# A change to a kernel

A Trainium2 kernel in raw Bass. Each change is traced through the code before it is run; then its result is given, and at the end why.

## The inputs

From the reference program:

~~~python
D_MODEL = 1024
BATCH = 1
SEQ = 1024
DEPTH = 1
HEAD_DIM = 64
BLOCK = 128
A_Q_HEADS = 6
A_KV_HEADS = 2
WINDOW = 128
A_WIDTH = A_Q_HEADS * HEAD_DIM
A_KV_WIDTH = A_KV_HEADS * HEAD_DIM
B_HEADS = 4
B_WIDTH = B_HEADS * HEAD_DIM
DECAY_RANK = 64
ICLR_RANK = 64
GATE_RANK = 128
GN_EPS = 64e-5
C_HEADS = 6
C_WIDTH = C_HEADS * HEAD_DIM
MIX_WIDTH = A_WIDTH + B_WIDTH + C_WIDTH
A_COLS = A_WIDTH + 2 * A_KV_WIDTH
B_COLS = 3 * B_WIDTH + DECAY_RANK + ICLR_RANK + GATE_RANK
C_COLS = 3 * C_WIDTH
IN_COLS = A_COLS + B_COLS + C_COLS
NUM_BUCKETS = 32
MAX_EXACT = NUM_BUCKETS // 2
MAX_DISTANCE = 128
N_EXPERTS = 16
N_GROUPS = 4
EXPERTS_PER_GROUP = N_EXPERTS // N_GROUPS
TOP_K = 2
D_FF_EXPERT = 256
LN_EPS = 1e-5
ALPHA = (2 * DEPTH) ** 0.25
BETA_INIT = (8 * DEPTH) ** -0.25
kernel_name = "hybrid_swa_rwkv7_stickbreak_grouped_moe"
_drawn_inputs = setup_inputs
def setup_inputs(seed: int = 0) -> dict:
    key = jax.random.key(seed)
    ks = iter(jax.random.split(key, 40))
    f32 = jnp.float32
    L = DEPTH
    nrm = lambda shape, s: jax.random.normal(next(ks), shape, f32) * s
    uni = lambda shape, lo, hi: jax.random.uniform(next(ks), shape, f32, lo, hi)
    return {
        "x": nrm((BATCH, SEQ, D_MODEL), 1.0),
        "ln0_g": 1.0 + nrm((D_MODEL,), 0.02),
        "ln0_b": nrm((D_MODEL,), 0.02),
        "w_in": nrm((L, D_MODEL, IN_COLS), D_MODEL ** -0.5),
        "w_out": nrm((L, MIX_WIDTH, D_MODEL), MIX_WIDTH ** -0.5 * BETA_INIT),
        "sinks": nrm((L, A_Q_HEADS), 0.5),
        "rel_bias": nrm((NUM_BUCKETS, A_Q_HEADS), 0.5),
        "shift_mu": uni((L, B_COLS), 0.0, 1.0),
        "decay_w0": uni((L, B_WIDTH), -6.0, -1.0),
        "decay_up": nrm((L, DECAY_RANK, B_WIDTH), 0.5 * DECAY_RANK ** -0.5),
        "iclr_a0": nrm((L, B_WIDTH), 0.1),
        "iclr_up": nrm((L, ICLR_RANK, B_WIDTH), ICLR_RANK ** -0.5),
        "gate_up": nrm((L, GATE_RANK, B_WIDTH), GATE_RANK ** -0.5),
        "k_k": 0.85 + nrm((L, B_WIDTH), 0.05),
        "k_a": 1.0 + nrm((L, B_WIDTH), 0.05),
        "r_k": nrm((L, B_HEADS, HEAD_DIM), 0.1),
        "lnx_g": 1.0 + nrm((L, B_WIDTH), 0.02),
        "lnx_b": nrm((L, B_WIDTH), 0.02),
        "ln1_g": 1.0 + nrm((L, D_MODEL), 0.02),
        "ln1_b": nrm((L, D_MODEL), 0.02),
        "router_w": nrm((D_MODEL, N_EXPERTS), D_MODEL ** -0.5),
        "router_bias": nrm((N_EXPERTS,), 0.01),
        "w_gate": nrm((L, N_EXPERTS, D_MODEL, D_FF_EXPERT), D_MODEL ** -0.5),
        "w_up": nrm((L, N_EXPERTS, D_MODEL, D_FF_EXPERT), D_MODEL ** -0.5),
        "w_down": nrm((L, N_EXPERTS, D_FF_EXPERT, D_MODEL), D_FF_EXPERT ** -0.5 * BETA_INIT),
        "ln2_g": 1.0 + nrm((L, D_MODEL), 0.02),
        "ln2_b": nrm((L, D_MODEL), 0.02),
    }
def setup_inputs(seed=0):
    import zlib
    import numpy as np
    out = dict(_drawn_inputs(seed))
    spreads = {}
    factors = {'sinks': 8.0,
     'decay_up': 3.05,
     'iclr_a0': 2.899,
     'lnx_g': 4.725,
     'lnx_b': 4.782,
     'ln2_g': 2.802,
     'ln2_b': 2.803}
    for name, (base, spread) in spreads.items():
        noise = np.random.default_rng([zlib.crc32(name.encode()), seed]).standard_normal(out[name].shape)
        drawn = base * np.exp(spread * noise) if base else spread * noise
        out[name] = __import__('jax').numpy.asarray(drawn.astype(out[name].dtype))
    for name, factor in factors.items():
        out[name] = (out[name] * factor).astype(out[name].dtype)
    return out
~~~

## The kernel

This version passes the check below. Parts that the changes do not touch are left out, as marked.

~~~python
from contextlib import ExitStack
import numpy as np
import concourse.bass as bass
from concourse import mybir
F32 = mybir.dt.float32
I32 = mybir.dt.int32
F32R = mybir.dt.float32r
U32 = mybir.dt.uint32
ALU = mybir.AluOpType
ACT = mybir.ActivationFunctionType
AX = mybir.AxisListType.X
P = 128
T = 1024
D = 1024
NT, ND = T // P, D // P
HALF = 512
HD = 64
CH = 64
# ... lines 19 to 31 left out
PC = {}
# ... lines 33 to 63 left out
    return np.concatenate([hot, outside], axis=1)
CONST = {}
# ... lines 66 to 76 left out
    return np.concatenate(out, axis=1).astype(np.int32)
N_LEVELS = 5
class Memory:
    def __init__(self, nc, start, end=229344):
        self.nc, self.at, self.end = nc, start, end
    def put(self, name, shape, dtype=F32):
        t = self.nc.alloc_sbuf_tensor_at(name, shape, dtype, offset=self.at)
        size = 4 * int(np.prod(shape[1:]))
        self.at += -(-size // 32) * 32
        assert self.at <= self.end, (name, self.at)
        return t
def bcast(ap, *dims):
    return bass.AP(ap.tensor, ap.offset, [list(ap.ap[0])] + [list(d) for d in dims])
def normalise_input(nc, ctx, x, ln_rows, w_cm, C, params, x_sb, hT, H, mem):
    sem = lambda n: ctx.enter_context(nc.semaphore(n))
    gb = H["gb"]
    stats = mem.put("ln0_stats", [P, NT, 12])
# ... lines 94 to 100 stand in the diff
    xn_done, rows_in, w_in = H["xn_done"], H["rows_in"], H["w_in"]
    const_sb, const_d, par_sb, par_d, mask_sb, mask_d = params
    with ExitStack() as inner:
        bank = [inner.enter_context(nc.psum_tensor(f"xT{d}", [P, HALF], F32)) for d in range(ND)]
        with nc.Block() as block:
# ... lines 106 to 112 stand in the diff
            def _(act):
                act.dma_start(const_sb[:], const_d).then_inc(const_in, 16)
                act.dma_start(par_sb[:], par_d).then_inc(const_in, 16)
                act.dma_start(mask_sb[:], mask_d).then_inc(const_in, 16)
                for k in range(2):
                    act.dma_start(gb[:, k, :], ln_rows[k:k + 1, :].to_broadcast([P, D])).then_inc(rows_in, 16)
# ... lines 119 to 126 left out
                                       bias=C("ln0_b", d), scale=C("ln0_g", d)).then_inc(hT_done, 1)
            @block.vector
# ... lines 129 to 135 stand in the diff
                        dve.wait_ge(stat, 2 * i + 2)
                        dve.bn_aggr(mv[:, i, :], stats[:, i, :]).then_inc(aggr, 1)
# ... lines 138 to 140 left out
                    for i in range(4 * half, 4 * half + 4):
                        dve.tensor_scalar(x_sb[:, i, :], x_sb[:, i, :], mv[:, i, 0:1], rstd[:, i:i + 1],
                                          ALU.subtract, ALU.mult).then_inc(xn_done, 1)
# ... lines 144 to 159 left out
def project(nc, ctx, w_cm, w_v, up_d, gate_d, qk_dram, h_dram, C, hT, pm, v_tok, R, H, mem):
    sem = lambda n: ctx.enter_context(nc.semaphore(n))
    AR, bt, bh, kh, gT, PT, bonus = (R[n] for n in ("AR", "bt", "bh", "kh", "g", "PT", "bonus"))
    wv_sb = R["wv"]
    w_ring, hb, gb, x_sb = H["w_ring"], H["hb"], H["gb"], H["x_sb"]
# ... lines 165 to 169 left out
    aT = mem.put("iclr", [P, 2, T])
# ... lines 171 to 177 left out
    w_in = H["w_in"]
# ... lines 179 to 183 left out
    stored = [sem("qk_stored0"), sem("qk_stored1")]
# ... lines 185 to 417 left out
def rwkv(nc, ctx, qk_dram, qk, qk_in, C, masks, pm, R, mixT, mem):
    sem = lambda n: ctx.enter_context(nc.semaphore(n))
# ... lines 420 to 426 left out
    X = mem.put("inverse", [P, 2, 4, P])
# ... lines 428 to 434 left out
    z_done, s_done, y_done, y_out = sem("z_done"), sem("s_done"), sem("y_done"), sem("y_out")
# ... lines 436 to 438 left out
        at = kind * 256 + ar * P
# ... lines 440 to 561 left out
                def step(name, st, i):
                    n = i // 2
                    B = bank[3 * st:3 * st + 3]
                    done = kept_act[st]
                    act.wait_ge(made[st], upto(MADE, n, "turn" if name in ("a_tok", "bh_tok") else name))
                    if name == "a_tok":
                        act.copy(XR[:, i, :, 0, :], B[0][:, 0:256].rearrange("p (h d) -> p h d", h=4)).then_inc(done, 1)
                    elif name == "bh_tok":
                        act.copy(bh_tok[:, i, :], B[0][:, 256:512]).then_inc(done, 1)
                    elif name[0] == "X":
                        act.copy(X[:, st, :, :], cols4(B[0][:])).then_inc(done, 1)
                    elif name[0] == "T":
                        act.copy(Tm[:, st, :, :], cols4(B[1][:])).then_inc(done, 1)
                    else:
                        act.copy(GU[:, st, :, :, :].rearrange("p a h d -> p h a d"),
                                 B[1][:].rearrange("p (h a d) -> p h a d", h=4, a=2)).then_inc(done, 1)
# ... lines 578 to 589 left out
                def step(name, st, i):
                    n = i // 2
                    B = bank[3 * st:3 * st + 3]
                    done = kept_dve[st]
                    was_made = lambda x: dve.wait_ge(made[st], upto(MADE, n, x))
                    own = lambda x: dve.wait_ge(done, upto(KEPT_DVE, n, x))
                    if name == "kh_tok":
                        was_made("turn")
                        dve.tensor_copy(kh_tok[:, i, :], B[1][:, 0:256]).then_inc(done, 1)
                    elif name == "v_tok":
                        dve.tensor_copy(v_tok[:, i, :], B[1][:, 256:512]).then_inc(done, 1)
                    elif name == "AV":
                        was_made("AV")
                        dve.tensor_copy(XR[:, i, :, 1, :],
                                        B[1][:, 0:256].rearrange("p (h d) -> p h d", h=4)).then_inc(done, 1)
                    elif name[0] == "A":
                        was_made(name)
                        if name == "A0" and i >= 2:
                            dve.wait_ge(y_done, i - 1)
                        dve.tensor_tensor(Am[:, st, int(name[1]), :], B[int(name[1]) % 3][:], C("chunk_mask"),
                                          ALU.mult).then_inc(done, 1)
                    elif name == "level0":
                        own("A3")
                        dve.tensor_tensor(XT[:, st, :, :], Am[:, st, :, 256:256 + P],
                                          bcast(C("level0"), [0, 4], [1, P]), ALU.mult).then_inc(done, 1)
                    elif name == "XT0":
                        own("level0")
                        dve.tensor_tensor(XT[:, st, :, :], XT[:, st, :, :], bcast(C("ident"), [0, 4], [1, P]),
                                          ALU.add).then_inc(done, 1)
                    elif name[0] == "Y":
                        was_made(name)
                        level = int(name[1]) - 1
                        dve.copy_predicated(XT[:, st, :, :], bcast(masks[:, level * P:(level + 1) * P], [0, 4], [1, P]),
                                            cols4(B[2][:])).then_inc(done, 1)
                    elif name == "RT":
                        was_made("RT")
                        dve.tensor_tensor(RT[:, st, :, :], B[2][:, 0:256].rearrange("p (g t) -> p g t", g=2),
                                          AR[:, :, i, 1, :], ALU.add).then_inc(done, 1)
                    else:
                        was_made("MT")
                        q = int(name[2])
                        cc, g = q // 2, q % 2
                        dve.scalar_tensor_tensor(MT[:, st, q, :], C("ident"), PT[:, g, 2 * i + cc:2 * i + cc + 1],
                                                 B[cc][:, g * P:(g + 1) * P], ALU.mult, ALU.add).then_inc(done, 1)
# ... lines 634 to 641 left out
UNITS = [(h, qg, kb) for h in range(6) for qg in range(2) for kb in range(4 * qg + 3, -1, -1)]
GN_FIRST, GN_EVERY, GN_LAGS = 6, 12, 8
def attend(nc, ctx, w_out_d, w_out, w_out_in, qk_dram, toep_dram, rel_d, hot_d, sinks_d, C, masks, v_tok, mixT, R, qk, qk_in, mem, upper):
    sem = lambda n: ctx.enter_context(nc.semaphore(n))
# ... lines 646 to 649 left out
    sp = mem.put("softplus", [P, ring, HALF])
# ... lines 651 to 660 left out
    late = Memory(nc, start, late_end)
# ... lines 662 to 679 left out
    first = [kb == 4 * qg + 3 for _, qg, kb in UNITS]
# ... lines 681 to 689 left out
        g, half = v // 2, v % 2
# ... lines 691 to 693 left out
    with ExitStack() as inner:
        gb = inner.enter_context(nc.psum_tensor("norm_bank", [P, HALF], F32))
# ... lines 696 to 879 left out
    with ExitStack() as inner:
# ... lines 881 to 883 left out
        blocks = lambda n: (1,) if n == 0 else (0, 1)
        keys = [slice(P, 256) if n == 0 else slice(0, 256) for n in range(NT)]
        with nc.Block() as block:
# ... lines 887 to 953 left out
            def _(dve):
                def row(n, j):
                    return st[:, n % 2, j, 0:6]
# ... lines 957 to 972 left out
                def normalise(n):
# ... lines 974 to 977 left out
                    dve.reciprocal(row(n, 5), row(n, 4)).then_inc(stat2, 1)
# ... lines 979 to 984 left out
                for n in range(NT + 1):
# ... lines 986 to 989 left out
                    if n:
                        dve.wait_ge(o_made, n)
                        dve.tensor_copy(mixT[:, 0:3, (n - 1) * P:n * P],
                                        ob[:, 0:3 * P].rearrange("p (j q) -> p j q", j=3)).then_inc(o_kept, 1)
# ... lines 994 to 1008 stand in the diff
def routing_constants():
    c = np.zeros((1, N_ROUTE), np.float32)
    c[0, 0:16] = np.arange(16)
# ... lines 1012 to 1040 stand in the diff
                                        offset=r_at + 4 * TOP_K * NT * SLOT_BLOCKS)
    big = lambda n: mem.put(n, [P, NT, 16])
    score, sel, selm, t16, oh1, oh2, both, base, rank = (
        big(n) for n in ("score", "sel", "sel_in_group", "t16", "first_choice", "second_choice", "both", "base", "rank"))
    n_e = mem.put("n_e", [P, 16])
    hi = mem.put("hi", [P, NT, 4, 2])
# ... lines 1047 to 1053 stand in the diff
    par_in = sem("route_in")
    m_made, resid, ln_stat, ln_aggr, ln_std, ln_rstd, xn = (sem(f"ln1_{n}") for n in (
        "m", "resid", "stat", "aggr", "std", "rstd", "xn"))
    xT_made, xT_kept, r_made, h1_mul, h1_done = (sem(n) for n in ("rt_xT_made", "rt_xT_kept", "rt_made", "h1_mul", "h1_done"))
    h1_out, ids_done, ids_summed = sem("h1_out"), sem("ids_done"), sem("ids_summed")
    scored, routed, counted, ranked = sem("scored"), sem("routed"), sem("counted"), sem("ranked")
    with ExitStack() as inner:
        mb = [inner.enter_context(nc.psum_tensor(f"m{b}", [P, HALF], F32)) for b in range(4)]
        xb = [inner.enter_context(nc.psum_tensor(f"rx{b}", [P, HALF], F32)) for b in range(2)]
        rbk = inner.enter_context(nc.psum_tensor("router_bank", [P, HALF], F32))
        cb = inner.enter_context(nc.psum_tensor("count_bank", [P, HALF], F32))
        with nc.Block() as block:
            @block.sync
            def _(sp):
                def load_h(i):
                    sp.dma_start(hb[:, i % 2, :], h_dram[i * P:(i + 1) * P, :]).then_inc(h_in[i % 2], 16)
                for i in range(2):
                    load_h(i)
                for k in range(4):
                    sp.dma_start(rows[:, k, :], rows4[k:k + 1, :].to_broadcast([P, D])).then_inc(par_in, 16)
                sp.dma_start(rw[:].rearrange("p k e -> p (k e)"), rw_d).then_inc(par_in, 16)
                sp.dma_start(rb[:], rb_d.to_broadcast([P, 16])).then_inc(par_in, 16)
                sp.dma_start(rc[:], route_d.to_broadcast([P, N_ROUTE])).then_inc(par_in, 16)
                for i in range(2, NT):
                    sp.wait_ge(resid, 2 * (i - 1))
                    load_h(i)
                    sp.wait_ge(h1_done, i - 1)
                    sp.dma_start(h1_dram[(i - 2) * P:(i - 1) * P, :], h1[:, i - 2, :]).then_inc(h1_out, 16)
# ... lines 1082 to 1089 stand in the diff
                def mix(i, between=None):
                    for half in range(2):
                        if half and between is not None:
# ... lines 1093 to 1100 left out
                def turn(i):
# ... lines 1102 to 1156 left out
            def _(dve):
# ... lines 1158 to 1186 left out
                for name in ROUTE_STEPS:
# ... lines 1188 to 1215 left out
                        ins = dve.tensor_tensor(t16[:], bcast(row("group16"), [0, NT], [1, 16]), per_token(gbest), ALU.is_equal)
# ... lines 1217 to 1262 left out
                        ins = dve.tensor_tensor_scan(ends, C("ones")[:, 0:16], blocks, 0.0, ALU.mult, ALU.add)
# ... lines 1264 to 1271 left out
                    elif name in ("sum1", "sum2"):
                        ins = dve.tensor_reduce(m1 if name == "sum1" else m2, t16[:], AX, ALU.add)
                    elif name in ("int1", "int2"):
# ... lines 1275 to 1288 stand in the diff
                        ins = dve.tensor_copy(plan[:], plan_f[0:1, :])
                    elif name == "ids_f":
                        dve.wait_ge(ids_done, 2 * TOP_K)
                        ins = dve.tensor_copy(ids_f[:], ids[:])
# ... lines 1293 to 1301 left out
                    elif name == "in_block":
                        dve.wait_ge(h1_mul, NT)
                        dve.wait_ge(xT_made, NT)
                        ins = dve.tensor_tensor(in_block[:], bcast(row("blocks"), [0, TOP_K * NT], [1, SLOT_BLOCKS]),
                                                bcast(flat(where[:, 0, :, :]), [1, TOP_K * NT], [0, SLOT_BLOCKS]), ALU.is_equal)
# ... lines 1307 to 1313 left out
                        ins = dve.tensor_copy(K["ids"][:, :, 0], summed[:, :, 0])
                    elif name == "slot_ids1":
                        ins = dve.tensor_scalar(K["ids"][:, :, 1], summed[:, :, 1], float(SPARE_ROW), None, ALU.add)
                    ins.then_inc(routed, 1)
                    n += 1
ROUTE_STEPS = ["sel", "hi", "lo", "top", "hi_min", "lo_max", "second", "gsum", "gmax", "g_is", "g_cand", "g_index",
               "in_group", "outside", "selm", "max1", "is1", "cand1", "index1", "hot1",
               "without1", "max2", "is2", "cand2", "index2", "hot2", "both", "s1", "w1", "s2", "w2", "wsum",
               "wrec", "gate1", "gate2", "base0", "base1", "base2", "base3", "base4", "base5", "base6", "base7",
               "base8", "rank", "edges", "blocks", "ends", "starts", "start_slots", "slot", "slot1", "sum1", "int1",
# ... lines 1324 to 1365 stand in the diff
        ab = inner.enter_context(nc.psum_tensor("act_bank", [P, HALF], F32))
        yb = [inner.enter_context(nc.psum_tensor(f"y_bank{b}", [P, HALF], F32)) for b in range(4)]
        with nc.Block() as block:
            @block.sync
# ... lines 1370 to 1385 stand in the diff
            @block.gpsimd
            def _(pool):
                def gather(s, b, uses):
                    wait(pool, xT_made, s - 1)
                    wait(pool, x_in[b], 16 * uses)
                    pool.tensor_copy(idx_x[:, b, :], idx[:, bass.ds(s, 1), :].rearrange("p o two -> p (o two)")).then_inc(idx_x_made, 1)
                    pool.wait_ge(idx_x_made, s + 1)
                    pool.tensor_tensor(turn[:], C("ones")[:, 0:1], C("ones")[:, 0:1], ALU.add)
                    pool.indirect_dma_start(xg[:, b, :], None, h1_dram,
                                            bass.IndirectOffsetOnAxis(ap=idx_x[:, b, 0:1], axis=0)).then_inc(x_in[b], 16)
                def scatter(s, b, uses):
                    wait(pool, y_out[b], 16 * uses)
                    pool.tensor_copy(idx_y[:, b, :], idx[:, bass.ds(s, 1), :].rearrange("p o two -> p (o two)")).then_inc(idx_y_made, 1)
                    pool.wait_ge(idx_y_made, s + 1)
# ... lines 1400 to 1562 stand in the diff
    R = 3
    yg = mem.put("y_rows", [P, R, TOP_K, D])
    f = mem.put("sum", [P, R, D])
    o = mem.put("normed", [P, R, D])
# ... lines 1567 to 1574 left out
    with nc.Block() as block:
        @block.sync
        def _(sp):
            def load(i):
                if i >= R:
                    sp.wait_ge(y2_done, i - R + 1)
                for k in range(TOP_K):
                    sp.dma_start(yg[:, i % R, k, :], y_dram[k * T + i * P:k * T + (i + 1) * P, :]
                                 ).then_inc(y_in[i % R], 16)
# ... lines 1584 to 1594 left out
        def _(act):
            def first(i):
# ... lines 1597 to 1645 left out
def hybrid_decoder(nc, d, out, dbg=None, stop=None):
    h_dram = nc.dram_tensor("h_scratch", [T, D], F32).ap()
    toep_dram = nc.dram_tensor("toeplitz_scratch", [6, P, N_TOEPLITZ], F32).ap()
    h1_dram = nc.dram_tensor("h1_scratch", [T, D], F32).ap()
    y_dram = nc.dram_tensor("y_scratch", [SPARE_ROW + 1, D], F32).ap()
    qk_dram = nc.dram_tensor("qk_scratch", [N_CM - N_B, P, T], F32).ap()
    with ExitStack() as ctx:
# ... lines 1653 to 1656 left out
        def C(name, k=0, n=None):
            if name in CONST:
                at, width = CONST[name]
                return const_sb[:, at:at + width]
            at = PC[name][0] + k
            return par_sb[:, at:at + (n or 1)]
# ... lines 1663 to 1673 left out
        zone = keep.at
        hT = keep.put("hT", [P, ND, T])
        mixT = nc.alloc_sbuf_tensor_at("mixT", [P, ND, T], F32, offset=zone)
        work = keep.at
# ... lines 1678 to 1681 left out
        w_out = nc.alloc_sbuf_tensor_at("w_out", [P, ND, D], F32, offset=work)
        w_out_in = ctx.enter_context(nc.semaphore("w_out_in"))
        qk = nc.alloc_sbuf_tensor_at("qk_ahead", [P, 2, 2, T], F32, offset=spent)
        qk_in = [ctx.enter_context(nc.semaphore(f"qk_in{b}")) for b in range(2)]
        ar_at = spent + 4 * N_B * T
        H = {"x_sb": pm, "w_ring": nc.alloc_sbuf_tensor_at("w_ring", [P, 2, ND * P], F32, offset=work),
             "hb": nc.alloc_sbuf_tensor_at("h_rows", [P, 2, D], F32, offset=ar_at),
             "gb": nc.alloc_sbuf_tensor_at("ln0_rows", [P, 2, D], F32, offset=ar_at + 8 * D)}
        for name in ("xn_done", "rows_in"):
            H[name] = ctx.enter_context(nc.semaphore(name))
        H["w_in"] = [ctx.enter_context(nc.semaphore(f"w_in{b}")) for b in range(2)]
        after_ring = work + 8 * ND * P
        late = Memory(nc, early, zone)
        K = {"h1": late.put("h1", [P, NT, D]), "rows": late.put("ln_rows", [P, 4, D]),
# ... lines 1696 to 1705 stand in the diff
                nc, ctx, d["x"], d["ln_rows"], d["w_cm"], C,
                (const_sb, d["consts"], par_sb, d["params"], mask_sb, d["masks"]), pm, hT, H, Memory(nc, after_ring)),
            "project": lambda: project(nc, ctx, d["w_cm"], d["w_v"], d["up"], d["gate_up"], qk_dram, h_dram, C, hT,
                                       pm, v_tok, R, H, Memory(nc, after_ring)),
            "rwkv": lambda: rwkv(nc, ctx, qk_dram, qk, qk_in, C, mask_sb, pm, R, mixT, Memory(nc, work)),
            "attend": lambda: attend(nc, ctx, d["w_out"], w_out, w_out_in, qk_dram, toep_dram, d["rel_bias"], d["bucket_hot"], d["sinks"], C, mask_sb,
# ... lines 1712 to 1720 stand in the diff
            stage()
            if stop == name:
                break
        if dbg is not None:
            dbg(nc, ctx, dict(hT=hT, pm=pm, ob=mixT[:, 3:5, :], v_tok=v_tok, mixT=mixT, par_sb=par_sb, h_dram=h_dram, qk_dram=qk_dram, h1_dram=h1_dram, **R, **K), out)
def lay_out(v):
# ... lines 1727 to 1734 left out
    for g in range(2):
        for kind in range(3):
            at = 256 * kind + P * g
# ... lines 1738 to 1745 left out
    w_out = np.concatenate([o[HD * (j + 3 * e):HD * (j + 3 * e + 1)] for j in range(3) for e in range(2)] + [o[384:]])
# ... lines 1747 to 1783 left out
~~~

## The check

Each version is built for the chip and then run in the instruction-level simulator with its race detector on. The run must end, and the outputs must be finite and agree with the reference within bounds. A version can fail by a data race, a semaphore race, a deadlock, NaN or inf, wrong values, a read of memory that it has not written, or a refusal by the build. The simulator fills memory that was never written with NaN and refuses most reads of bytes that still belong to an earlier tile.

## Change 1, to the kernel above

~~~diff
--- before.py
+++ after.py
@@ -94,7 +94,7 @@
     mv = mem.put("ln0_mv", [P, NT, 2])
     std = mem.put("ln0_std", [P, NT])
     rstd = mem.put("ln0_rstd", [P, NT])
-    x_in = [sem(f"x_in{i}") for i in range(NT)]
+    x_in = [sem(f"x_in{i}") for i in range(NT // 2)]
     const_in = sem("const_in")
     stat, aggr, std_done, rstd_done = sem("ln0_stat"), sem("ln0_aggr"), sem("ln0_std"), sem("ln0_rstd")
     xT_done, hT_done = sem("xT_done"), sem("hT_done")
@@ -106,7 +106,7 @@
             @block.sync
             def _(sp):
                 for i in range(NT):
-                    sp.dma_start(x_sb[:, i, :], x[i * P:(i + 1) * P, :]).then_inc(x_in[i], 16)
+                    sp.dma_start(x_sb[:, i, :], x[i * P:(i + 1) * P, :]).then_inc(x_in[i // 2], 16)
                 for t in range(2):
                     sp.dma_start(H["w_ring"][:, t, :], w_cm[t]).then_inc(w_in[t], 16)
             @block.scalar
@@ -129,7 +129,7 @@
             def _(dve):
                 for half in range(2):
                     for i in range(4 * half, 4 * half + 4):
-                        dve.wait_ge(x_in[i], 16)
+                        dve.wait_ge(x_in[i // 2], 32)
                         for k in range(2):
                             dve.bn_stats(stats[:, i, 6 * k:6 * k + 6],
                                          x_sb[:, i, k * HALF:(k + 1) * HALF]).then_inc(stat, 1)
@@ -994,15 +994,16 @@
 N_EXPERTS, N_GROUPS, PER_GROUP, TOP_K, FF = 16, 4, 4, 2, 256
 MAX_BLOCKS = TOP_K * T // P + N_EXPERTS - 1 + 1
 MIN_BLOCKS = TOP_K * T // P
-PLAN_ENDS = MAX_BLOCKS + 1
+PLANNED = MAX_BLOCKS + 1
+PLAN_ENDS = PLANNED + 1
 PLAN = PLAN_ENDS + N_EXPERTS
-EXPERTS_AT = 108672
+EXPERTS_AT = 105600
 W_COLS = 2 * ND * FF + 2 * D
 N_WBUF = 3
 SPARE_ROW = TOP_K * T
-SLOT_BLOCKS = MAX_BLOCKS + 1
+SLOT_BLOCKS = MAX_BLOCKS + 2
 BIG = 1e30
-ROUTE = {"iota16": (0, 16), "group16": (16, 16), "iota4": (32, 4), "edges": (36, 8), "blocks": (48, 33),
+ROUTE = {"iota16": (0, 16), "group16": (16, 16), "iota4": (32, 4), "edges": (36, 8), "blocks": (48, 34),
          "iota16_far": (84, 16), "iota4_far": (100, 4), "places": (104, P)}
 N_ROUTE = 104 + P
 FAR = 100.0
@@ -1012,29 +1013,29 @@
     c[0, 16:32] = np.arange(16) // PER_GROUP
     c[0, 32:36] = np.arange(4)
     c[0, 36:44] = np.arange(8) * P
-    c[0, 48:81] = np.arange(33)
+    c[0, 48:82] = np.arange(34)
     c[0, 84:100] = np.arange(16) + FAR
     c[0, 100:104] = np.arange(4) + FAR
     c[0, 104:] = np.arange(P)
     return c
-def mix_and_route(nc, ctx, wgu_d, wd_d, h_dram, h1_dram, rows4, rw_d, rb_d, route_d, C, mixT, w_out, w_out_in, K, mem):
+def mix_and_route(nc, ctx, wgu_d, wd_d, h_dram, h1_dram, rows4, rw_d, rb_d, route_d, C, mixT, w_out, w_out_in, K, mem, upper):
     sem = lambda n: ctx.enter_context(nc.semaphore(n))
     h1, rows, gates, slots, plan = K["h1"], K["rows"], K["gates"], K["slots"], K["plan"]
     hb_at = mem.at
     hb = mem.put("h_in", [P, 2, D])
     r_at = mem.at
     r = mem.put("residual", [P, 2, D])
-    xT = mem.put("h1_T", [P, ND, P])
+    xT = upper.put("h1_T", [P, ND, P])
     rw = mem.put("router_w", [P, ND, 16])
     rb = mem.put("router_bias", [P, 16])
-    rc = mem.put("route_consts", [P, N_ROUTE])
+    rc = upper.put("route_consts", [P, N_ROUTE])
     stats = mem.put("ln1_stats", [P, 12])
     mv = mem.put("ln1_mv", [P, NT, 2])
     std = mem.put("ln1_std", [P, NT, 2])
     ids = mem.put("token_ids", [P, TOP_K, NT, 2], I32)
-    ids_f = mem.put("ids_f", [P, TOP_K, NT, 2])
-    where_i = mem.put("where_i", [P, 2, TOP_K, NT], I32)
-    where = mem.put("where", [P, 2, TOP_K, NT])
+    ids_f = upper.put("ids_f", [P, TOP_K, NT, 2])
+    where_i = upper.put("where_i", [P, 2, TOP_K, NT], I32)
+    where = upper.put("where", [P, 2, TOP_K, NT])
     at_place = nc.alloc_sbuf_tensor_at("at_place", [P, TOP_K * NT, P], F32, offset=hb_at)
     in_block = nc.alloc_sbuf_tensor_at("in_block", [P, TOP_K * NT, SLOT_BLOCKS], F32, offset=r_at)
     block_ids = nc.alloc_sbuf_tensor_at("block_ids", [P, TOP_K * NT, SLOT_BLOCKS, 2], F32,
@@ -1047,7 +1048,7 @@
     lo = mem.put("lo", [P, NT, 4, 2])
     g4 = mem.put("g4", [P, 3, NT, 4])
     t8 = mem.put("t8", [P, 6, NT])
-    cmp_ = mem.put("block_compare", [P, 32, 16])
+    cmp_ = upper.put("block_compare", [P, PLANNED, 16])
     e16 = mem.put("e16", [P, 4, 16])
     plan_f = mem.put("plan_f", [P, PLAN])
     h_in = [sem("h_in0"), sem("h_in1")]
@@ -1082,8 +1083,7 @@
                 for i in range(NT - 2, NT):
                     sp.wait_ge(h1_done, i + 1)
                     sp.dma_start(h1_dram[i * P:(i + 1) * P, :], h1[:, i, :]).then_inc(h1_out, 16)
-                for e in range(2):
-                    load_expert(sp, e, K, wgu_d, wd_d)
+                load_expert(sp, 0, K, wgu_d, wd_d)
                 sp.wait_ge(h1_out, 16 * NT)
             @block.tensor
             def _(pe):
@@ -1275,14 +1275,14 @@
                         k = int(name[3]) - 1
                         ins = dve.tensor_copy(slots[:, k, :], (m1, m2)[k])
                     elif name == "ended":
-                        ins = dve.tensor_tensor(cmp_[:], bcast(row("blocks")[:, 0:32], [1, 32], [0, 16]),
-                                                bcast(ends, [0, 32], [1, 16]), ALU.is_ge)
+                        ins = dve.tensor_tensor(cmp_[:], bcast(row("blocks")[:, 0:PLANNED], [1, PLANNED], [0, 16]),
+                                                bcast(ends, [0, PLANNED], [1, 16]), ALU.is_ge)
                     elif name == "expert":
-                        ins = dve.tensor_reduce(plan_f[:, 0:32], cmp_[:], AX, ALU.add)
+                        ins = dve.tensor_reduce(plan_f[:, 0:PLANNED], cmp_[:], AX, ALU.add)
                     elif name == "expert_max":
-                        ins = dve.tensor_scalar(plan_f[:, 0:32], plan_f[:, 0:32], float(N_EXPERTS - 1), None, ALU.min)
+                        ins = dve.tensor_scalar(plan_f[:, 0:PLANNED], plan_f[:, 0:PLANNED], float(N_EXPERTS - 1), None, ALU.min)
                     elif name == "total":
-                        ins = dve.tensor_scalar(plan_f[:, MAX_BLOCKS:MAX_BLOCKS + 1], ends[:, 15:16], float(-MIN_BLOCKS), None, ALU.add)
+                        ins = dve.tensor_scalar(plan_f[:, PLANNED:PLANNED + 1], ends[:, 15:16], float(-MIN_BLOCKS), None, ALU.add)
                     elif name == "plan_ends":
                         ins = dve.tensor_copy(plan_f[:, PLAN_ENDS:PLAN], ends)
                     elif name == "plan":
@@ -1324,42 +1324,50 @@
                "slot2", "sum2", "int2", "ids_f", "block", "place", "where", "in_block", "block_ids0", "block_ids1", "at_place",
                "ended", "expert", "expert_max", "total", "plan_ends", "plan", "slot_ids0", "slot_ids1"]
 ROUTED = {name: k + 1 for k, name in enumerate(ROUTE_STEPS)}
-def weight_buffer(e):
-    return 2 * e % N_WBUF
 def load_expert(eng, e, K, wgu_d, wd_d):
-    w = weight_buffer(e)
+    w = e % N_WBUF
     n = 2 * ND * FF
     eng.dma_start(K["experts"][:, w, 0:n], wgu_d[e, :, :]).then_inc(K["experts_in"][w], 16)
     eng.dma_start(K["experts"][:, w, n:n + 2 * D], wd_d[e, :, :]).then_inc(K["experts_in"][w], 16)
-def experts(nc, ctx, h1_dram, y_dram, wgu_d, wd_d, out, C, K, mem):
+def experts(nc, ctx, h1_dram, y_dram, wgu_d, wd_d, out, C, K, mem, upper):
     sem = lambda n: ctx.enter_context(nc.semaphore(n))
-    h1, rows, gates, slots, plan = K["h1"], K["rows"], K["gates"], K["slots"], K["plan"]
-    W = K["experts"]
-    WG = W[:, :, 0:2 * ND * FF].rearrange("p w (k f) -> p w k f", k=ND)
-    WD = W[:, :, 2 * ND * FF:2 * ND * FF + 2 * D].rearrange("p w (k f) -> p w k f", k=2)
-    w_in = K["experts_in"]
-    idx = K["ids"]
+    h1, rows, plan, idx, W, w_in = (K[n] for n in ("h1", "rows", "plan", "ids", "experts", "experts_in"))
+    GROUP = ND * FF
     idx_x = mem.put("gather_ids", [P, 2, 2], I32)
     idx_y = mem.put("scatter_ids", [P, 2, 2], I32)
     turn = mem.put("turn", [P, 1])
     xg = mem.put("slot_rows", [P, 2, D])
-    xT = mem.put("slot_rows_T", [P, ND, P])
+    x_hi, x_lo = (mem.put(f"slot_rows_T_{n}", [P, ND, P], F32R) for n in ("hi", "lo"))
     sg = mem.put("silu_gate", [P, FF])
     ac = mem.put("act", [P, FF])
-    aT = mem.put("act_T", [P, 2, P])
+    a_hi, a_lo = (mem.put(f"act_T_{n}", [P, 2, P], F32R) for n in ("hi", "lo"))
     y = mem.put("slot_out", [P, 2, D])
-    w_ready, stored = sem("weights_ready"), sem("blocks_stored")
+    w_hi, w_lo = (upper.put(f"weights_{n}", [P, W_COLS], F32R) for n in ("hi", "lo"))
+    w_ready, split_done = sem("weights_ready"), sem("blocks_split")
+    hi_made = [sem(f"weights_hi{group}") for group in range(3)]
+    lo_made = sem("weights_lo")
     x_in, y_out = ([sem(f"{n}{b}") for b in range(2)] for n in ("xg_in", "y_out"))
     idx_x_made, idx_y_made = sem("idx_x_made"), sem("idx_y_made")
-    gu_made, xT_made, d_made, aT_made = sem("gu_made"), sem("xg_T_made"), sem("down_made"), sem("act_T_made")
-    xT_act, xT_dve, silu_done, act_done, aT_kept = (sem(n) for n in ("xT_kept_act", "xT_kept_dve", "silu_done", "act_done", "act_T_kept"))
+    half_made, gu_made, xT_made, d_made, aT_made = sem("gu_half_made"), sem("gu_made"), sem("xg_T_made"), sem("down_made"), sem("act_T_made")
+    x_hi_made, x_lo_made, silu_done, act_done, a_made = (sem(n) for n in ("x_hi_made", "x_lo_made", "silu_done", "act_done", "act_T_kept"))
     y_act, y_dve = sem("y_kept_act"), sem("y_kept_dve")
-    trips = lambda eng: eng.snap((eng.value_load(plan[0:1, MAX_BLOCKS:MAX_BLOCKS + 1], min_val=0,
-                                                 max_val=MAX_BLOCKS - MIN_BLOCKS) + 1) // 2 + MIN_BLOCKS // 2,
-                                 min_val=MIN_BLOCKS // 2, max_val=MAX_BLOCKS // 2)
+    def trips(eng):
+        more = eng.value_load(plan[0:1, PLANNED:PLANNED + 1], min_val=0, max_val=MAX_BLOCKS - MIN_BLOCKS)
+        return eng.snap((more + 1) // 2 + MIN_BLOCKS // 2, min_val=MIN_BLOCKS // 2, max_val=MAX_BLOCKS // 2)
     def wait(eng, s, value):
         if not isinstance(value, int) or value > 0:
             eng.wait_ge(s, value)
+    def expert(eng, s):
+        return eng.value_load(plan[0:1, bass.ds(s, 1)], min_val=0, max_val=N_EXPERTS - 1)
+    def raw(eng, e, at, n):
+        w = eng.snap(e % N_WBUF, min_val=0, max_val=N_WBUF - 1)
+        return W[:, bass.ds(w, 1), at:at + n].rearrange("p o c -> p (o c)")
+    def run(eng, step, n):
+        for s in range(4):
+            step(s, s % 2, s // 2)
+        with eng.Fori(2, n) as q:
+            for b in range(2):
+                step(2 * q + b, b, q)
     with ExitStack() as inner:
         gub = inner.enter_context(nc.psum_tensor("gu_bank", [P, HALF], F32))
         xb = [inner.enter_context(nc.psum_tensor(f"xg_bank{b}", [P, HALF], F32)) for b in range(2)]
@@ -1370,16 +1378,17 @@
             def _(sp):
                 load = lambda e: load_expert(sp, e, K, wgu_d, wd_d)
                 def signal(e):
-                    sp.wait_ge(w_in[weight_buffer(e)], 32 * (e // N_WBUF + 1))
+                    sp.wait_ge(w_in[e % N_WBUF], 32 * (e // N_WBUF + 1))
                     sp.nop().then_inc(w_ready, 1)
+                signal(0)
                 for b in range(2):
                     sp.wait_ge(x_in[b], 16)
+                load(1)
                 load(2)
-                signal(0)
                 for e in range(N_WBUF, N_EXPERTS):
                     signal(e - N_WBUF + 1)
                     at = PLAN_ENDS + e - N_WBUF
-                    sp.wait_ge(stored, sp.value_load(plan[0:1, at:at + 1], min_val=0, max_val=MAX_BLOCKS) + 1)
+                    sp.wait_ge(split_done, sp.value_load(plan[0:1, at:at + 1], min_val=0, max_val=MAX_BLOCKS) + 1)
                     load(e)
                 for e in range(N_EXPERTS - N_WBUF + 1, N_EXPERTS):
                     signal(e)
@@ -1400,163 +1409,158 @@
                     pool.wait_ge(y_act, s + 1)
                     pool.wait_ge(y_dve, s + 1)
                     wait(pool, y_out[1 - b], 16 * (uses + b))
-                    pool.tensor_tensor(turn[:], C("ones")[:, 0:1], C("ones")[:, 0:1], ALU.add).then_inc(stored, 1)
+                    pool.tensor_tensor(turn[:], C("ones")[:, 0:1], C("ones")[:, 0:1], ALU.add)
                     pool.indirect_dma_start(y_dram, bass.IndirectOffsetOnAxis(ap=idx_y[:, b, 1:2], axis=0),
                                             y[:, b, :], None).then_inc(y_out[b], 16)
-                pool.memset(turn[:], 0).then_inc(stored, 1)
-                n = trips(pool)
+                def step(s, b, q):
+                    gather(s + 2, b, q + 1)
+                    if not isinstance(s, int) or s >= 2:
+                        scatter(s - 2, b, q - 1)
+                    pool.wait_ge(hi_made[2], s + 1)
+                    pool.wait_ge(lo_made, 2 * (s + 1))
+                    e = expert(pool, s)
+                    pool.tensor_tensor(w_lo[:, 2 * GROUP:], raw(pool, e, 2 * GROUP, 2 * D), w_hi[:, 2 * GROUP:].bitcast(F32),
+                                       ALU.subtract).then_inc(split_done, 1)
+                pool.memset(turn[:], 0).then_inc(split_done, 1)
                 gather(0, 0, 0)
                 gather(1, 1, 0)
-                gather(2, 0, 1)
-                def trip(q):
-                    gather(2 * q + 1, 1, q)
-                    scatter(2 * q - 2, 0, q - 1)
-                    gather(2 * q + 2, 0, q + 1)
-                    scatter(2 * q - 1, 1, q - 1)
-                trip(1)
-                with pool.Fori(2, n) as q:
-                    trip(q)
-                scatter(2 * n - 2, 0, n - 1)
-                scatter(2 * n - 1, 1, n - 1)
+                n = trips(pool)
+                run(pool, step, n)
+                for b in range(2):
+                    scatter(2 * n - 2 + b, b, n - 1)
                 for b in range(2):
                     pool.wait_ge(y_out[b], 16 * n)
+                    pool.wait_ge(x_in[b], 16 * (n + 1))
             @block.tensor
             def _(pe):
-                def weights_of(s):
-                    e = pe.value_load(plan[0:1, bass.ds(s, 1)], min_val=0, max_val=N_EXPERTS - 1)
-                    pe.wait_ge(w_ready, e + 1)
-                    return pe.snap((e * 2) % N_WBUF, min_val=0, max_val=N_WBUF - 1)
-                def gate_up(q, b):
-                    s = 2 * q + b
-                    w = weights_of(s)
-                    pe.wait_ge(xT_act, s + 1)
-                    pe.wait_ge(xT_dve, s + 1)
+                def gate_up(s):
+                    pe.wait_ge(x_hi_made, s + 1)
+                    pe.wait_ge(x_lo_made, s + 1)
                     wait(pe, act_done, s)
-                    for k in range(ND):
-                        mm = pe.matmul(gub[:], xT[:, k, :], WG[:, bass.ds(w, 1), k, :].rearrange("p o f -> p (o f)"), start=k == 0, stop=k == ND - 1)
-                    mm.then_inc(gu_made, 1)
-                def turn_x(q, b):
-                    s = 2 * q + b
+                    for half in range(2):
+                        pe.wait_ge(hi_made[half], s + 1)
+                        pe.wait_ge(lo_made, 2 * s + half + 1)
+                        for k in range(half * ND // 2, (half + 1) * ND // 2):
+                            for x, w in ((x_hi, w_hi), (x_hi, w_lo), (x_lo, w_hi)):
+                                mm = pe.matmul(gub[:], x[:, k, :], w[:, k * HALF:(k + 1) * HALF],
+                                               start=k == 0 and w is w_hi and x is x_hi, stop=k == ND - 1 and x is x_lo)
+                        mm.then_inc(gu_made if half else half_made, 1)
+                def turn_x(s, b, q):
                     pe.wait_ge(x_in[b], 16 * (q + 1))
-                    wait(pe, xT_act, s)
-                    wait(pe, xT_dve, s)
+                    wait(pe, x_hi_made, s)
+                    wait(pe, x_lo_made, s)
                     for k in range(ND):
                         mm = pe.transpose(xb[k // 4][:, (k % 4) * P:(k % 4 + 1) * P], xg[:, b, k * P:(k + 1) * P], C("ident"))
                     mm.then_inc(xT_made, 1)
-                def down(q, b):
-                    s = 2 * q + b
-                    w = weights_of(s)
-                    pe.wait_ge(aT_kept, s + 1)
+                def down(s, b):
+                    pe.wait_ge(hi_made[2], s + 1)
+                    pe.wait_ge(split_done, s + 2)
+                    pe.wait_ge(a_made, 2 * (s + 1))
                     wait(pe, y_act, s - 1)
                     wait(pe, y_dve, s - 1)
                     for half in range(2):
                         for k in range(2):
-                            mm = pe.matmul(yb[2 * b + half][:], aT[:, k, :], WD[:, bass.ds(w, 1), k, half * HALF:(half + 1) * HALF].rearrange("p o f -> p (o f)"),
-                                           start=k == 0, stop=k == 1)
+                            at = 2 * GROUP + k * D + half * HALF
+                            for a, w in ((a_hi, w_hi), (a_hi, w_lo), (a_lo, w_hi)):
+                                mm = pe.matmul(yb[2 * b + half][:], a[:, k, :], w[:, at:at + HALF],
+                                               start=k == 0 and w is w_hi and a is a_hi, stop=k == 1 and a is a_lo)
                     mm.then_inc(d_made, 1)
-                def turn_act(q, b):
-                    s = 2 * q + b
+                def turn_act(s):
                     pe.wait_ge(act_done, s + 1)
-                    wait(pe, aT_kept, s)
+                    wait(pe, a_made, 2 * s)
                     for k in range(2):
                         mm = pe.transpose(ab[:, k * P:(k + 1) * P], ac[:, k * P:(k + 1) * P], C("ident"))
                     mm.then_inc(aT_made, 1)
+                def step(s, b, q):
+                    gate_up(s)
+                    turn_x(s + 1, 1 - b, q + b)
+                    if not isinstance(s, int) or s:
+                        down(s - 1, 1 - b)
+                    turn_act(s)
                 n = trips(pe)
-                turn_x(0, 0)
-                gate_up(0, 0)
-                turn_x(0, 1)
-                turn_act(0, 0)
-                gate_up(0, 1)
-                turn_x(1, 0)
-                down(0, 0)
-                turn_act(0, 1)
-                def trip(q):
-                    gate_up(q, 0)
-                    turn_x(q, 1)
-                    down(q - 1, 1)
-                    turn_act(q, 0)
-                    gate_up(q, 1)
-                    turn_x(q + 1, 0)
-                    down(q, 0)
-                    turn_act(q, 1)
-                trip(1)
-                with pe.Fori(2, n) as q:
-                    trip(q)
-                down(n - 1, 1)
+                turn_x(0, 0, 0)
+                run(pe, step, n)
+                down(2 * n - 1, 1)
             @block.scalar
             def _(act):
-                def keep_xT(s):
+                def high(s, group, e):
+                    at, n = group * GROUP, GROUP if group < 2 else 2 * D
+                    act.wait_ge(w_ready, e + 1)
+                    if group < 2:
+                        wait(act, (half_made, gu_made)[group], s)
+                    else:
+                        wait(act, d_made, s)
+                    act.copy(w_hi[:, at:at + n], raw(act, e, at, n)).then_inc(hi_made[group], 1)
+                def x_high(s):
                     act.wait_ge(xT_made, s + 1)
                     wait(act, gu_made, s)
-                    act.copy(xT[:, 0:4, :].rearrange("p k t -> p (k t)"), xb[0][:]).then_inc(xT_act, 1)
-                def silu(s):
+                    for b in range(2):
+                        ins = act.copy(x_hi[:, 4 * b:4 * b + 4, :].rearrange("p k t -> p (k t)"), xb[b][:])
+                    ins.then_inc(x_hi_made, 1)
+                def keep_y(s, b, q):
+                    act.wait_ge(d_made, s + 1)
+                    wait(act, y_out[b], 16 * q)
+                    act.copy(y[:, b, 0:HALF], yb[2 * b][:]).then_inc(y_act, 1)
+                def step(s, b, q):
+                    e = expert(act, s + 1)
+                    high(s + 1, 0, e)
                     act.wait_ge(gu_made, s + 1)
                     wait(act, act_done, s)
                     act.activation(sg[:], gub[:, 0:FF], ACT.Silu).then_inc(silu_done, 1)
-                def keep_y(q, b):
-                    s = 2 * q + b
-                    act.wait_ge(d_made, s + 1)
-                    wait(act, y_out[b], 16 * q)
-                    act.copy(y[:, b, 0:HALF], yb[2 * b][:]).then_inc(y_act, 1)
+                    x_high(s + 1)
+                    high(s + 1, 1, e)
+                    if not isinstance(s, int) or s:
+                        keep_y(s - 1, 1 - b, q - 1 + b)
+                    high(s, 2, expert(act, s))
                 n = trips(act)
-                keep_xT(0)
-                silu(0)
-                keep_xT(1)
-                silu(1)
-                keep_xT(2)
-                keep_y(0, 0)
-                def trip(q):
-                    silu(2 * q)
-                    keep_xT(2 * q + 1)
-                    keep_y(q - 1, 1)
-                    silu(2 * q + 1)
-                    keep_xT(2 * q + 2)
-                    keep_y(q, 0)
-                trip(1)
-                with act.Fori(2, n) as q:
-                    trip(q)
-                keep_y(n - 1, 1)
+                x_high(0)
+                e = expert(act, 0)
+                high(0, 0, e)
+                high(0, 1, e)
+                run(act, step, n)
+                keep_y(2 * n - 1, 1, n - 1)
             @block.vector
             def _(dve):
-                def keep_xT(s):
-                    dve.wait_ge(xT_made, s + 1)
-                    wait(dve, gu_made, s)
-                    dve.tensor_copy(xT[:, 4:8, :].rearrange("p k t -> p (k t)"), xb[1][:]).then_inc(xT_dve, 1)
-                def act_mul(s):
+                def low(s, group, e):
+                    at = group * GROUP
+                    dve.wait_ge(hi_made[group], s + 1)
+                    dve.tensor_tensor(w_lo[:, at:at + GROUP], raw(dve, e, at, GROUP), w_hi[:, at:at + GROUP].bitcast(F32),
+                                      ALU.subtract).then_inc(lo_made, 1)
+                def x_low(s):
+                    dve.wait_ge(x_hi_made, s + 1)
+                    for b in range(2):
+                        part = slice(4 * b, 4 * b + 4)
+                        ins = dve.tensor_tensor(x_lo[:, part, :].rearrange("p k t -> p (k t)"), xb[b][:],
+                                                x_hi[:, part, :].rearrange("p k t -> p (k t)").bitcast(F32), ALU.subtract)
+                    ins.then_inc(x_lo_made, 1)
+                def keep_y(s, b, q):
+                    dve.wait_ge(d_made, s + 1)
+                    wait(dve, y_out[b], 16 * q)
+                    dve.tensor_copy(y[:, b, HALF:], yb[2 * b + 1][:]).then_inc(y_dve, 1)
+                def step(s, b, q):
+                    e = expert(dve, s + 1)
+                    low(s + 1, 0, e)
                     dve.wait_ge(silu_done, s + 1)
                     wait(dve, aT_made, s)
                     dve.tensor_tensor(ac[:], sg[:], gub[:, FF:2 * FF], ALU.mult).then_inc(act_done, 1)
-                def keep_aT(s):
+                    x_low(s + 1)
+                    low(s + 1, 1, e)
+                    if not isinstance(s, int) or s:
+                        keep_y(s - 1, 1 - b, q - 1 + b)
                     dve.wait_ge(aT_made, s + 1)
                     wait(dve, d_made, s)
-                    dve.tensor_copy(aT[:].rearrange("p k t -> p (k t)"), ab[:, 0:2 * P]).then_inc(aT_kept, 1)
-                def keep_y(q, b):
-                    s = 2 * q + b
-                    dve.wait_ge(d_made, s + 1)
-                    wait(dve, y_out[b], 16 * q)
-                    dve.tensor_copy(y[:, b, HALF:], yb[2 * b + 1][:]).then_inc(y_dve, 1)
+                    turned = ab[:, 0:2 * P]
+                    dve.tensor_copy(a_hi[:].rearrange("p k t -> p (k t)"), turned).then_inc(a_made, 1)
+                    dve.wait_ge(a_made, 2 * s + 1)
+                    dve.tensor_tensor(a_lo[:].rearrange("p k t -> p (k t)"), turned,
+                                      a_hi[:].rearrange("p k t -> p (k t)").bitcast(F32), ALU.subtract).then_inc(a_made, 1)
                 n = trips(dve)
-                keep_xT(0)
-                act_mul(0)
-                keep_xT(1)
-                keep_aT(0)
-                act_mul(1)
-                keep_xT(2)
-                keep_y(0, 0)
-                keep_aT(1)
-                def trip(q):
-                    act_mul(2 * q)
-                    keep_xT(2 * q + 1)
-                    keep_y(q - 1, 1)
-                    keep_aT(2 * q)
-                    act_mul(2 * q + 1)
-                    keep_xT(2 * q + 2)
-                    keep_y(q, 0)
-                    keep_aT(2 * q + 1)
-                trip(1)
-                with dve.Fori(2, n) as q:
-                    trip(q)
-                keep_y(n - 1, 1)
+                x_low(0)
+                e = expert(dve, 0)
+                low(0, 0, e)
+                low(0, 1, e)
+                run(dve, step, n)
+                keep_y(2 * n - 1, 1, n - 1)
 def combine(nc, ctx, y_dram, out, K, mem):
     sem = lambda n: ctx.enter_context(nc.semaphore(n))
     h1, rows, gates = K["h1"], K["rows"], K["gates"]
@@ -1696,10 +1700,8 @@
              "gates": late.put("gates", [P, 2, NT]), "slots": late.put("slots", [P, 2, NT], I32),
              "plan": late.put("plan", [1, PLAN], I32), "ids": late.put("slot_ids", [P, SLOT_BLOCKS, 2], I32)}
         first = EXPERTS_AT
-        step = (work + 4 * ND * D - first) // 8 * 4
-        assert late.at < first and first + 4 * W_COLS <= zone and first + 2 * step + 4 * W_COLS <= 229344
-        K["experts"] = bass.AP(nc.alloc_sbuf_tensor_at("expert_weights", [P, (2 * step) // 4 + W_COLS], F32, offset=first), 0,
-                               [[(2 * step) // 4 + W_COLS, P], [step // 4, N_WBUF], [1, W_COLS]])
+        assert late.at < first and first + 4 * W_COLS <= zone
+        K["experts"] = nc.alloc_sbuf_tensor_at("expert_weights", [P, N_WBUF, W_COLS], F32, offset=first)
         K["experts_in"] = [ctx.enter_context(nc.semaphore(f"expert_in{b}")) for b in range(N_WBUF)]
         stages = {
             "normalise": lambda: normalise_input(
@@ -1712,9 +1714,9 @@
                                      v_tok, mixT, R, qk, qk_in, Memory(nc, spent, gate_at), Memory(nc, work + 4 * ND * D)),
             "route": lambda: mix_and_route(nc, ctx, d["w_gate_up"], d["w_down"], h_dram, h1_dram, d["ln_rows"][2:6, :], d["router_w"],
                                            d["router_bias"], d["route"], C, mixT, w_out, w_out_in, K,
-                                           Memory(nc, late.at, first)),
+                                           Memory(nc, late.at, first), Memory(nc, work + 4 * ND * D)),
             "experts": lambda: experts(nc, ctx, h1_dram, y_dram, d["w_gate_up"], d["w_down"], out, C, K,
-                                       Memory(nc, late.at, first)),
+                                       Memory(nc, late.at, first), Memory(nc, first + 4 * N_WBUF * W_COLS)),
             "combine": lambda: combine(nc, ctx, y_dram, out, K, Memory(nc, late.at)),
         }
         for name, stage in stages.items():
~~~

### Trace

1. Hunks in order.
- `normalise_input`: four `x_in` semaphores instead of eight, shared by pairs, wait 32.
- Constants: `PLANNED` = 33, `PLAN_ENDS` = 34, `PLAN` = 50, `EXPERTS_AT` = 105600, `SLOT_BLOCKS` = 34; `blocks` row has 34 entries.
- `mix_and_route`: `h1_T`, `route_consts`, `ids_f`, `where_i`, `where`, `block_compare` move to `upper`; only expert 0 is loaded there; plan steps use 33 columns.
- `load_expert`: buffer `e % 3`.
- `experts`: weights, rows and activations split into F32R hi and lo; new semaphores `hi_made[3]`, `lo_made`, `split_done`, `half_made`, `x_hi_made`, `x_lo_made`, `a_made`; all five engine programs rewritten.
- `hybrid_decoder`: contiguous weight ring; `upper` passed to two stages.

2. Does the shared `x_in` admit an early wait? `x_in[i // 2]` receives 16 + 16, and `dve.wait_ge(x_in[i // 2], 32)` asks for the whole total. The Trainium skill (DMA) warns that an intermediate count on a shared semaphore says nothing about which transfer landed. Here no third DMA feeds it, so 32 means both tiles. Harmless.

3. Plan indices. MAX_BLOCKS = 16 + 16 = 32. Sum of ceilings over 16 experts is at most 31, so `more` ≤ 15 and n ≤ 16. Last block is 2n−1 = 31. `expert(act, s + 1)` reads plan[32], inside 33; `gather(s + 2)` reads idx[33], inside 34. The row occupies 48..81, before 84. Total is written at 33 and read at 33; ends at 34..49. Consistent.

4. Space. W_COLS = 4096 + 2048 = 6144, or 24576 bytes. Ring: 105600 + 73728 = 179328; `w_hi` and `w_lo` add 49152, giving 228480 against 229344. Fits by 864.
Route `upper`: 4096 + 928 + 3·128 + 2112 = 7520 bytes after `w_out`. The old assert kept work + 32768 + 24576 ≤ 229344, so it fits.
`in_block` 2176 plus `block_ids` 4352 = 6528, inside the 8192 of `residual`. Experts' `mem`: 96 + 8192·2 + 8192 + 2048 + 2048 = 28768 bytes, so `late.at` must be ≤ 76832. The old route total, 30976 bytes under 108672, proves only `late.at` ≤ 77696. `early` is left out, so a small band remains undecided.

5. Early load in route: `load_expert(sp, 0, ...)` writes 105600..130176, asserted ≤ `zone`; route's `mem` ends at `first`. Expert 1 and 2 buffers overlap `mixT`, `w_out` and route's `upper`, but `load(1)` and `load(2)` stand in the experts block. Route's constants are therefore not overwritten while read.

6. Weight reuse. `sp.wait_ge(split_done, ... + 1)` with ends[e−3]: the memset gives 1, and the split of block s gives s + 2. Block ends−1 split yields ends + 1, the awaited value. Is that also after ACT's and DVE's reads of the raw buffer? Pool's split waits `hi_made[2]` ≥ s + 1 and `lo_made` ≥ 2(s + 1); DVE's `low` itself waits on `hi_made[0]` and `hi_made[1]`. All raw readers are covered.
`load(e)` on w_in[e % 3] comes after `signal(e - 2)`, hence after load e−3 was confirmed; no mixed count.

7. Can the prefetch deadlock? ACT at step s does `high(s + 1, 0, e)` before `high(s, 2, ...)`. It needs w_ready ≥ e + 1, thus `signal(e)`, which for e = 2 to 14 follows SP's wait for ends[e−2]. With every expert nonempty, expert e−1 owns block s, so ends[e−2] ≤ s, demanding split_done ≥ s + 1, the split of block s−1. Pool does that from ACT step s−1. No cycle.
Were expert e−1 empty for such an e, ends[e−2] = s + 1 would demand the split of s, which waits for ACT behind the same wait: a deadlock. With 1024 random tokens, two choices and `router_bias` of 0.01, about 128 tokens reach each expert. An empty one is not expected with these inputs.

8. First trips across engines. Pool gathers 0 and 1; PE `turn_x(0)` waits x_in[0] ≥ 16; ACT `x_high(0)`, `high(0,0)`, `high(0,1)`; DVE `x_low(0)`, then both lows. PE `gate_up(0)` waits lo_made 1 then 2. ACT step 0 waits half_made 1, gu_made 1, then xT_made 2 from `turn_x(1)`; `high(0,2)` needs nothing earlier. Pool splits block 0, split_done 2. PE step 1 `down(0)` needs split_done 2 and a_made 2. All are produced earlier.
Middle, s = 6 (b 0, q 3): Pool gather(8,0,4) waits xT_made 7 and x_in[0] ≥ 64 (gathers 0,2,4,6); scatter(4,0,2) waits y_act 5, from ACT step 5. ACT `keep_y(5,1,2)` waits y_out[1] ≥ 32, scatters 1 and 3; scatter 3 is in Pool step 5. Order is acyclic.
Last: gather(2n+1), `turn_x(2n)`, `down(2n-1,1)`, scatters 2n−2 and 2n−1, then y_out 16n and x_in 16(n+1). Counts agree, since each x_in got n + 1 gathers.

9. Overwrites of split weights. Group 0 of s+1 waits half_made s + 1, whose matmuls waited lo_made 2s + 1, so DVE and PE reads are over. Group 1 waits gu_made. Group 2 waits d_made ≥ s, and `down(s-1)` waited split_done ≥ s + 1, so Pool's read is over too. Pool's `w_lo` write follows `hi_made[2]`, hence the same d_made. Closed.

10. Rows and activations. `x_high(s+1)` waits gu_made s + 1, after `gate_up(s)`, which itself waited for `x_low(s)`. `turn_x(s+1)` waits both x semaphores at s + 1 before rewriting xb. DVE reads xb only after ACT's second copy. That increment rests on ScalarE being strict FIFO, as the Trainium skill (PSUM) states. `a_lo` reads `a_hi` after `dve.wait_ge(a_made, 2 * s + 1)`, so the same-engine read is guarded. `ac`, `sg`, `ab` keep their act_done, aT_made and a_made guards.

11. Accumulation. In `gub`, start is true only at k = 0, hi × hi; `w is w_hi and x is x_hi` holds once there. No other group opens between the halves, and the readers wait gu_made. Each `yb` bank likewise starts once and ends at a_lo × w_hi, k = 1. Terms are hi·hi + hi·lo + lo·hi; only lo·lo is dropped, a tiny error. Eight banks remain in use.

12. Legality. Pool touches SBUF only. DVE subtracts take one PSUM input at most, all starting at partition 0. F32R operands are all written as F32R; reads for subtraction use `bitcast(F32)`. `e % N_WBUF` now runs on more engines, and ACT takes more value loads; register limits are not shown. Semaphores: 24 against 19 in experts, minus four `x_in`, so one more overall.

13. Weighing: nothing printed yields a certain fault. Leftover risks are `late.at` in the 864-byte band, register or semaphore limits, and an empty expert. The riskiest new access is the reload of a raw weight buffer that three engines read, closed by Pool's waits before `split_done`. The forecast is that the version should pass.

Verdict before the run: it passes the check (chance of passing: 77 in 100).

### Result

The version passed the check.

## Why change 1 passed

A near version read memory that it had not written, or went out of bounds:

~~~text
RuntimeError: Attempt to read data for sbuf tensor weights_hi_6511 (id: 122) accessed memory that's potentially conflicting with
  - w_out_68 (line 1685, 
~~~

From that version to this one (the hunks that bear on the fault; 3 others are left out):

~~~diff
--- before.py
+++ after.py
@@ -1345,5 +1345,6 @@
     w_hi, w_lo = (upper.put(f"weights_{n}", [P, W_COLS], F32R) for n in ("hi", "lo"))
     w_ready, split_done = sem("weights_ready"), sem("blocks_split")
-    hi_made, lo_made = sem("weights_hi"), sem("weights_lo")
+    hi_made = [sem(f"weights_hi{group}") for group in range(3)]
+    lo_made = sem("weights_lo")
     x_in, y_out = ([sem(f"{n}{b}") for b in range(2)] for n in ("xg_in", "y_out"))
     idx_x_made, idx_y_made = sem("idx_x_made"), sem("idx_y_made")
@@ -1416,5 +1417,5 @@
                     if not isinstance(s, int) or s >= 2:
                         scatter(s - 2, b, q - 1)
-                    pool.wait_ge(hi_made, 3 * (s + 1))
+                    pool.wait_ge(hi_made[2], s + 1)
                     pool.wait_ge(lo_made, 2 * (s + 1))
                     e = expert(pool, s)
@@ -1438,5 +1439,5 @@
                     wait(pe, act_done, s)
                     for half in range(2):
-                        pe.wait_ge(hi_made, 3 * s + half + 1)
+                        pe.wait_ge(hi_made[half], s + 1)
                         pe.wait_ge(lo_made, 2 * s + half + 1)
                         for k in range(half * ND // 2, (half + 1) * ND // 2):
@@ -1453,5 +1454,5 @@
                     mm.then_inc(xT_made, 1)
                 def down(s, b):
-                    pe.wait_ge(hi_made, 3 * (s + 1))
+                    pe.wait_ge(hi_made[2], s + 1)
                     pe.wait_ge(split_done, s + 2)
                     pe.wait_ge(a_made, 2 * (s + 1))
@@ -1490,5 +1491,5 @@
                     else:
                         wait(act, d_made, s)
-                    act.copy(w_hi[:, at:at + n], raw(act, e, at, n)).then_inc(hi_made, 1)
+                    act.copy(w_hi[:, at:at + n], raw(act, e, at, n)).then_inc(hi_made[group], 1)
                 def x_high(s):
                     act.wait_ge(xT_made, s + 1)
@@ -1523,5 +1524,5 @@
                 def low(s, group, e):
                     at = group * GROUP
-                    dve.wait_ge(hi_made, 3 * s + group + 1)
+                    dve.wait_ge(hi_made[group], s + 1)
                     dve.tensor_tensor(w_lo[:, at:at + GROUP], raw(dve, e, at, GROUP), w_hi[:, at:at + GROUP].bitcast(F32),
                                       ALU.subtract).then_inc(lo_made, 1)
~~~

The easiest place to break was the order of ACT's three weight copies. The prologue runs `high(0, 0, e)` and `high(0, 1, e)`; step 0 then runs `high(s + 1, 0, e)` and `high(s + 1, 1, e)` before `high(s, 2, expert(act, s))`. Group 0 of block 1 is thus copied before group 2 of block 0.

In the near version all copies raised one `hi_made`: the count was 3 after `high(1, 0)`, 4 after `high(1, 1)`, and 5 only after `high(0, 2)`. Pool's `pool.wait_ge(hi_made, 3 * (s + 1))` asks for 3 at s = 0, so Pool could read `w_hi[:, 2 * GROUP:]` with group 2 still unwritten. Those bytes could still be `w_out`'s, and the message names exactly `weights_hi` against `w_out`. That Pool is the reader is likely; the message does not print the instruction. PE's `down` had the same short count but also waits for Pool through `split_done`.

Here `hi_made[group]` rises once per block and group, and `pool.wait_ge(hi_made[2], s + 1)` can be met only by block s's own group 2 copy. The deciding rule, that a count proves a copy only if it cannot be reached without that copy's increment or a later one that shows the copy complete, comes from the code.

On a chip. No chip run of this version is shown, and a pass in the simulator leaves that open.

The trace in hindsight. The forecast was right. Steps 6 and 9 decided it: they hold the readers to `hi_made[2]` or the matching group. Step 7 notes that ACT issues group 2 of a block after group 0 of the next, but only for the deadlock question, not for the counts.

Step 5 is false in "Expert 1 and 2 buffers overlap `mixT`, `w_out` and route's `upper`": with zone at least 130176, `upper` starts at 195712 or later, past the ring's end at 179328; `w_hi` and `w_lo` are what can overlap it.

The pass settles the 864-byte band of step 4 and the register and semaphore limits of step 12 for this build. The first rested on left-out lines, the second on limits that are not shown. Step 7's deadlock with an empty expert remains in the passing version by the code; not run.

To carry over. When a software pipeline issues one block's last part after the next block's first part, write down the running value of any semaphore they share and check which copy really meets each wait. A separate semaphore per part removes that ambiguity.
